# A change to a kernel

A Trainium2 kernel in Tile for eight cores. Each change is traced through the code before it is run; then its result is given, and at the end why.

## The inputs

From the reference program:

~~~python
D_MODEL = 1024
BATCH = 1
SEQ = 1024
DEPTH = 2
CHUNK = 64
Q_BLOCK = 128
N_MIXERS = 2
N_ATTN_LAYERS = (DEPTH + 1) // 2
N_RET_LAYERS = DEPTH // 2
DA_HEADS = 8
DA_HEAD_DIM = D_MODEL // (2 * DA_HEADS)
DA_V_DIM = 2 * DA_HEAD_DIM
DA_QK_WIDTH = 2 * DA_HEADS * DA_HEAD_DIM
DA_V_WIDTH = DA_HEADS * DA_V_DIM
DA_IN_WIDTH = 2 * DA_QK_WIDTH + 2 * DA_V_WIDTH
RET_HEADS = 4
RET_QK_DIM = D_MODEL // RET_HEADS
RET_V_DIM = 2 * RET_QK_DIM
RET_QK_WIDTH = RET_HEADS * RET_QK_DIM
RET_V_WIDTH = RET_HEADS * RET_V_DIM
RET_IN_WIDTH = 2 * RET_QK_WIDTH + 2 * RET_V_WIDTH
NORM_EPS = 1e-6
HEAD_NORM_EPS = 1e-5
kernel_name = "hybrid_diffattn_retention_streaming_block"
_drawn_inputs = setup_float32
def setup_float32(seed: int = 0) -> dict:
    key = jax.random.key(0)
    ks = jax.random.split(key, 16)
    D = D_MODEL
    nrm = jax.random.normal
    return {
        "x": nrm(ks[0], (BATCH, SEQ, D), jnp.float32),
        "c": nrm(ks[1], (BATCH, D), jnp.float32),
        "ada_w": nrm(ks[2], (DEPTH, D, 3 * D), jnp.float32) * (0.5 * D ** -0.5),
        "ada_b": nrm(ks[3], (DEPTH, 3 * D), jnp.float32) * 0.01,
        "pre_gain": 1.0 + 0.05 * nrm(ks[4], (DEPTH, D), jnp.float32),
        "post_gain": 1.0 + 0.05 * nrm(ks[5], (DEPTH, D), jnp.float32),
        "da_w_in": nrm(ks[6], (N_ATTN_LAYERS, D, DA_IN_WIDTH), jnp.float32) * D ** -0.5,
        "da_w_out": nrm(ks[7], (N_ATTN_LAYERS, DA_V_WIDTH, D), jnp.float32) * DA_V_WIDTH ** -0.5,
        "da_lambda_q1": 0.1 * nrm(ks[8], (N_ATTN_LAYERS, DA_HEAD_DIM), jnp.float32),
        "da_lambda_k1": 0.1 * nrm(ks[9], (N_ATTN_LAYERS, DA_HEAD_DIM), jnp.float32),
        "da_lambda_q2": 0.1 * nrm(ks[10], (N_ATTN_LAYERS, DA_HEAD_DIM), jnp.float32),
        "da_lambda_k2": 0.1 * nrm(ks[11], (N_ATTN_LAYERS, DA_HEAD_DIM), jnp.float32),
        "da_subln_gain": 1.0 + 0.05 * nrm(ks[12], (N_ATTN_LAYERS, DA_V_DIM), jnp.float32),
        "ret_w_in": nrm(ks[13], (N_RET_LAYERS, D, RET_IN_WIDTH), jnp.float32) * D ** -0.5,
        "ret_w_out": nrm(ks[14], (N_RET_LAYERS, RET_V_WIDTH, D), jnp.float32) * RET_V_WIDTH ** -0.5,
    }
def setup_float32(seed=0):
    import zlib
    import numpy as np
    out = dict(_drawn_inputs(seed))
    spreads = {}
    factors = {'ada_b': 2.814, 'da_lambda_k1': 8.0, 'da_lambda_q2': 8.0, 'da_subln_gain': 3.814}
    for name, (base, spread) in spreads.items():
        noise = np.random.default_rng([zlib.crc32(name.encode()), seed]).standard_normal(out[name].shape)
        drawn = base * np.exp(spread * noise) if base else spread * noise
        out[name] = __import__('jax').numpy.asarray(drawn.astype(out[name].dtype))
    for name, factor in factors.items():
        out[name] = (out[name] * factor).astype(out[name].dtype)
    return out
def setup_inputs():
    return {k: jnp.asarray(v).astype(jnp.bfloat16) for k, v in setup_float32(0).items()}
~~~

## The kernel

This version passes the check below.

~~~python
import numpy as np
import ml_dtypes
from concourse import mybir
import concourse.bass as bass
ALL = [list(range(8))]
BF = mybir.dt.bfloat16
F32 = mybir.dt.float32
AF = mybir.ActivationFunctionType
OP = mybir.AluOpType
AX = mybir.AxisListType
NEG = -1.0e30
def input_shard_spec():
    S = ("core_a", "core_b", "hbm")
    return {"ada_w": (None, None, S), "ada_b": (None, S)}
def _tables():
    bf = ml_dtypes.bfloat16
    i = np.arange(128)
    cb = np.zeros((8, 128, 256), np.float32)
    kaug = np.zeros((8, 2, 1024), np.float32)
    qaug = np.ones((2, 1024), np.float32)
    cf = np.zeros((8, 128, 256 + 32), np.float32)
    for c in range(8):
        slope = 2.0 ** -(c + 1)
        q, k = i[:, None], i[None, :]
        d = np.where(k > q, -2.0 * slope * (k - q), 0.0)
        d = np.where(k // 64 > q // 64, NEG, d)
        cb[c, :, 0:128] = d
        cb[c, :, 128:256] = d.T
        pos = np.arange(1024)
        kaug[c, 0] = slope * (pos & ~7)
        kaug[c, 1] = slope * (pos & 7)
        h, s = c // 2, c % 2
        lg = np.log(1.0 - 2.0 ** (-5.0 - h))
        u, f = i // 64, i % 64
        qrel = 128 * u + 64 * s + f
        for b in range(2):
            krel = 128 * b + i
            dist = np.abs(qrel[None, :] - krel[:, None])
            ok = (krel[:, None] // 64) <= (qrel[None, :] // 64)
            cf[c, :, b * 128:(b + 1) * 128] = np.where(ok, np.exp(lg * (dist - qrel[None, :])) / 16.0, 0.0)
        for kt in range(8):
            cf[c, :, 256 + kt] = np.exp(lg * (512 - 128 * kt - i)) / 16.0
            cf[c, :, 264 + kt] = np.exp(lg * (512 - 256 * (kt // 2)))
        for j in range(4):
            qs = np.exp(lg * (256 * j + qrel - 512))
            cf[c, :, 272 + j] = qs
            cf[c, :, 276 + j] = qs * qs / 512.0
    return cb.astype(bf), kaug.astype(bf), qaug.astype(bf), cf, np.eye(128).astype(bf)
class Hold:
    def __init__(self, make, slots):
        self.make, self.slots, self.readers, self.t, self.slot = make, slots, [], None, None
    def alloc(self, shape, dt=F32):
        self.t = self.make(self.slot, shape, dt)
        return self.t
class Sched:
    HOP, SELF = 0.2, 0.13
    def __init__(self):
        self.ops, self.names, self.count = [], [], {}
    def op(self, eng, fn, deps=(), rel=0.0, bonus=0.0, acq=()):
        deps = {d for d in deps if d is not None}
        self.ops.append([eng, fn, deps, rel, bonus, list(acq)])
        nm = fn.__name__
        self.count[nm] = self.count.get(nm, -1) + 1
        self.names.append(f"{nm}{self.count[nm]}")
        return len(self.ops) - 1
    def plan(self, t0=0.0, delta=0.0):
        n = len(self.ops)
        succ = [[] for _ in range(n)]
        for i, o in enumerate(self.ops):
            for d in o[2]:
                succ[d].append(i)
        level = [0.0] * n
        for i in reversed(range(n)):
            level[i] = min(self.ops[i][0].values()) + self.ops[i][4] + max([level[j] + self.HOP for j in succ[i]], default=0.0)
        free, end, where, owner = {}, {}, {}, {}
        left = [len(o[2]) for o in self.ops]
        ready = [i for i in range(n) if not left[i]]
        order = []
        while ready:
            cand = []
            for i in ready:
                eng, fn, deps, rel, _, acq = self.ops[i]
                pick = []
                for h in acq:
                    best = None
                    for sl in h.slots:
                        if sl in [p[1] for p in pick if p]:
                            continue
                        o = owner.get(sl)
                        if o is None:
                            f = 0.0
                        elif all(r in end for r in o.readers):
                            f = max(end[r] for r in o.readers) + self.HOP
                        else:
                            continue
                        if best is None or f < best[0]:
                            best = (f, sl)
                    pick.append(best)
                if any(p is None for p in pick):
                    continue
                for e, dur in eng.items():
                    st = max([rel, free.get(e, t0)] + [p[0] for p in pick])
                    for d in deps:
                        st = max(st, end[d] + (self.SELF if where[d] == e else self.HOP))
                    cand.append((st, -level[i], st + dur, i, e, dur, pick))
            m = min(cand, key=lambda c: c[:4])
            b = min((c for c in cand if c[4] == m[4] and c[0] <= m[0] + min(delta, delta * m[5])), key=lambda c: (c[1], c[0]))
            b = min((c for c in cand if c[3] == b[3]), key=lambda c: c[2])
            st, _, en, i, e, dur, pick = b
            ready.remove(i)
            end[i], where[i], free[e] = en, e, en
            for h, p in zip(self.ops[i][5], pick):
                owner[p[1]] = h
                h.slot = p[1]
            order.append((st, len(order), i, e))
            for j in succ[i]:
                left[j] -= 1
                if not left[j]:
                    ready.append(j)
        assert len(order) == n
        order.sort()
        self.order = order
        self.trace = [(st, end[i], e, self.ops[i][1].__name__) for st, _, i, e in order]
        return max(end.values())
    def run(self, t0=0.0, deltas=(0.0, 0.1, 0.2, 0.3)):
        best = min((self.plan(t0, d), d) for d in deltas)
        t_end = self.plan(t0, best[1])
        for _, _, i, e in self.order:
            self.ops[i][1](e)
        return t_end
def kernel(tc, ins, outs):
    nc = tc.nc
    x, out = ins["x"][0], outs[0][0]
    cb_np, kaug_np, qaug_np, cf_np, id_np = _tables()
    cb_d = nc.inline_tensor(cb_np, name="cb_tab")
    kaug_d = nc.inline_tensor(kaug_np, name="kaug_tab")
    qaug_d = nc.inline_tensor(qaug_np, name="qaug_tab")
    cf_d = nc.inline_tensor(cf_np, name="cf_tab")
    id_d = nc.inline_tensor(id_np, name="id_tab")
    pids = nc.sync.partition_id()
    chain = []
    def bulk(out_, in_, eng=None, lag=2):
        d = (eng or nc.sync).dma_start(out=out_, in_=in_)
        if len(chain) >= lag:
            tc.add_manual_dep(d.ins, chain[-lag].ins.name,
                              mybir.DependencyInfo(mybir.DependencyClass.Sync, mybir.DependencyReason.DATA),
                              reason="bulk order")
        chain.append(d)
        return d
    def after(d, p):
        tc.add_manual_dep(d.ins, p.ins.name,
                          mybir.DependencyInfo(mybir.DependencyClass.Sync, mybir.DependencyReason.DATA),
                          reason="order")
    class Strict:
        def __init__(self, eng):
            self.eng = eng
        def __getattr__(self, nm):
            f = getattr(self.eng, nm)
            def call(*a, **k):
                return tc.keep_in_program_order(f(*a, **k))
            return call
    PE, VE, SE, GE = Strict(nc.tensor), Strict(nc.vector), Strict(nc.scalar), Strict(nc.gpsimd)
    def act(out_, in_, fn, **kw):
        return SE.activation(out=out_, in_=in_, func=fn, **kw)
    def table(nm):
        tc.keep_in_program_order(nc.scalar.preload_act_table_set(nm))
    from contextlib import ExitStack
    with ExitStack() as top:
        cp = top.enter_context(tc.sbuf_pool(name="cp", bufs=1))
        wpool = top.enter_context(tc.sbuf_pool(name="wpool", bufs=1))
        lay0 = ExitStack()
        lp = lay0.enter_context(tc.sbuf_pool(name="lp", bufs=1))
        tp = lay0.enter_context(tc.sbuf_pool(name="tp", bufs=2))
        ps = lay0.enter_context(tc.psum_pool(name="ps", bufs=1))
        ada = [lp.tile([128, 8, 384], BF, name=f"ada{l}") for l in range(2)]
        rows = cp.tile([48, 128], BF, name="rows")
        ident = cp.tile([128, 128], BF, name="ident")
        lamrow = cp.tile([1, 4, 64], BF, name="lamrow")
        xs = lp.tile([128, 8, 1024], BF, name="xs")
        ws = lp.tile([128, 8, 512], BF, name="ws")
        wo0 = wpool.tile([128, 8, 1024], BF, name="wo0")
        wqk = wpool.tile([128, 8, 2048], BF, name="wqk", tag="wA")
        wv = wpool.tile([128, 8, 2048], BF, name="wv", tag="wB")
        crow = cp.tile([8, 128], BF, name="crow")
        brow = cp.tile([6, 128], BF, name="brow")
        xr = x.rearrange("(t p) d -> p t d", p=128)
        nc.sync.dma_start(out=crow[:], in_=ins["c"][0].rearrange("(t p) -> t p", p=128))
        nc.sync.dma_start(out=ident[:], in_=id_d[:, :])
        for i in range(2):
            nc.sync.dma_start(out=xs[:, i], in_=xr[:, i])
        nc.sync.dma_start(out=ada[0][:], in_=ins["ada_w"][0].rearrange("(t p) n -> p t n", p=128))
        nc.sync.dma_start(out=brow[:], in_=ins["ada_b"].rearrange("l (t p) -> (l t) p", p=128))
        for i in range(2, 4):
            nc.sync.dma_start(out=xs[:, i], in_=xr[:, i])
        nc.gpsimd.dma_start(out=rows[0:16], in_=ins["pre_gain"].rearrange("l (t p) -> (l t) p", p=128))
        nc.gpsimd.dma_start(out=rows[16:32], in_=ins["post_gain"].rearrange("l (t p) -> (l t) p", p=128))
        nc.gpsimd.dma_start(out=rows[32:33], in_=ins["da_subln_gain"][:, :])
        for i, nm in enumerate(["da_lambda_q1", "da_lambda_k1", "da_lambda_q2", "da_lambda_k2"]):
            nc.gpsimd.dma_start(out=lamrow[0:1, i], in_=ins[nm][:, :])
        table("natural_log_exp_and_others")
        qT = lp.tile([128, 2, 1024], BF, name="qT")
        kT = lp.tile([128, 2, 1024], BF, name="kT")
        onesf = cp.tile([1, 128], F32, name="onesf")
        eps5 = cp.tile([128, 1], F32, name="eps5")
        eps6 = cp.tile([128, 1], F32, name="eps6")
        VE.memset(eps6[:], 1e-6)
        VE.memset(eps5[:], 1e-5)
        VE.memset(onesf[:], 1.0)
        va = lp.tile([128, 8, 128], BF, name="va")
        sg = lp.tile([128, 8, 128], BF, name="sg")
        hT = lp.tile([128, 8, 1024], BF, name="hT")
        ss = cp.tile([128, 8], F32, name="ss")
        rr = cp.tile([128, 8], F32, name="rr")
        dg = lp.tile([128, 8, 128], BF, name="dg")
        ysend = lp.tile([128, 8, 128], BF, name="ysend")
        mh = cp.tile([128, 8], F32, name="mh")
        VE.memset(mh[:], -0.5)
        rT = ps.tile([128, 512], F32, name="rT", tag="t4", bufs=1)
        PE.matmul(rT[:, 0:8], lhsT=crow[:], rhs=ident[0:8, 0:8], start=True, stop=True)
        col = cp.tile([128, 33], F32, name="col")
        cc_ = cp.tile([128, 14], F32, name="cc_")
        sc_f = cp.tile([128, 8], F32, name="sc_f")
        scb = cp.tile([128, 8], BF, name="scb")
        VE.tensor_copy(cc_[:, 0:8], rT[:, 0:8])
        act(sc_f[:], cc_[:, 0:8], AF.Exp, scale=-1.0)
        VE.tensor_scalar(out=sc_f[:], in0=sc_f[:], scalar1=1.0, scalar2=None, op0=OP.add)
        VE.reciprocal(sc_f[:], sc_f[:])
        VE.tensor_tensor(out=scb[:], in0=sc_f[:], in1=cc_[:, 0:8], op=OP.mult)
        gc8 = cp.tile([128, 1], F32, name="gc8")
        def cols():
            rT2 = ps.tile([128, 512], F32, name="rT2", tag="t5", bufs=1)
            PE.matmul(rT2[:, 0:33], lhsT=rows[0:33], rhs=ident[0:33, 0:33], start=True, stop=True)
            VE.tensor_copy(col[:], rT2[:, 0:33])
            VE.tensor_scalar(out=gc8[:], in0=col[:, 32:33], scalar1=0.4, scalar2=None, op0=OP.mult)
        modc = [None, None]
        trig = [None, None]
        mps = {}
        def mod_mm(l):
            mp = ps.tile([128, 512], F32, name="mp", tag="t6", bufs=1)
            for i in range(3):
                for kt in range(8):
                    PE.matmul(mp[:, i:i + 1], lhsT=ada[l][:, kt, i * 128:(i + 1) * 128], rhs=scb[:, kt:kt + 1],
                              start=(kt == 0), stop=(kt == 7))
            mps[l] = mp
        def mod_add(l):
            ms = cp.tile([128, 3], F32, name=f"ms{l}")
            d = VE.tensor_tensor(out=ms[:], in0=mps[l][:, 0:3], in1=cc_[:, 8 + 3 * l:11 + 3 * l], op=OP.add)
            mps[l] = cp.tile([128, 8, 3], F32, name=f"mo{l}")
            return ms, d
        def mod_fin(l):
            mf = mps[l][:].rearrange("p a b -> p (a b)")
            A = cp.tile([128, 8], F32, name=f"A{l}")
            VE.scalar_tensor_tensor(out=A[:], in0=mf[:, 8:16], scalar=1.0, in1=col[:, 8 * l:8 * l + 8],
                                    op0=OP.add, op1=OP.mult)
            modc[l] = (mf, A)
        rT3 = ps.tile([128, 512], F32, name="rT3", tag="t7", bufs=1)
        sh = cp.tile([128, 2], F32, name="sh")
        def sq(t, c0=0, c1=1024, dst=None):
            dst = ss[:, t:t + 1] if dst is None else dst
            def squares(e):
                jk = tp.tile([128, 1024], BF, name="jk")
                if e == "A":
                    act(jk[:, c0:c1], xs[:, t, c0:c1], AF.Square, scale=1.0 / 32, accum_out=dst)
                else:
                    VE.tensor_tensor_reduce(out=jk[:, c0:c1], in0=xs[:, t, c0:c1], in1=xs[:, t, c0:c1], scale=1.0 / 1024, scalar=0.0,
                                            op0=OP.mult, op1=OP.add, accum_out=dst)
            return squares
        def rs_a(t, n):
            act(rr[:, t:t + n], ss[:, t:t + n], AF.Ln, bias=eps6[:])
            act(rr[:, t:t + n], rr[:, t:t + n], AF.Exp, scale=-0.5)
        def dgs(tt):
            VE.tensor_scalar(out=dg[:, tt], in0=ident[:], scalar1=rr[:, tt:tt + 1], scalar2=None, op0=OP.mult)
        sq(0)("A")
        sq(1)("V")
        rs_a(0, 2)
        dgs(0)
        dgs(1)
        mod_mm(0)
        PE.matmul(rT3[:, 0:6], lhsT=brow[:], rhs=ident[0:6, 0:6], start=True, stop=True)
        VE.tensor_copy(cc_[:, 8:14], rT3[:, 0:6])
        ms0, ms0_i = mod_add(0)
        with tc.collective(replica_groups=ALL, shared_outs=[mps[0][:]], sems=1) as cc:
            inc = cc.remote_dma_broadcast_einops(mps[0][:], ms0[:], remote_sem=cc.sems[0], repeat="R p f -> S p R f")
            cc.wait_inc(cc.sems[0], inc, acquire=[mps[0][:]])
        cols()
        lp_ = cp.tile([1, 2, 64], F32, name="lp_")
        le = cp.tile([1, 2], F32, name="le")
        nl1 = cp.tile([1, 1], F32, name="nl1")
        nlam = cp.tile([128, 1], F32, name="nlam")
        lr = lamrow[:].rearrange("p (a b) d -> p a b d", b=2)
        VE.tensor_tensor(out=lp_[:], in0=lr[:, :, 0], in1=lr[:, :, 1], op=OP.mult)
        VE.tensor_reduce(out=le[:], in_=lp_[:], axis=AX.X, op=OP.add)
        act(le[:], le[:], AF.Exp)
        VE.tensor_scalar(out=nl1[:], in0=le[:, 1:2], scalar1=le[:, 0:1], scalar2=-0.2, op0=OP.subtract, op1=OP.add)
        lps = ps.tile([128, 512], F32, name="lps", tag="t4", bufs=1)
        PE.matmul(lps[:, 0:1], lhsT=onesf[:], rhs=nl1[:], start=True, stop=True)
        VE.tensor_copy(nlam[:], lps[:, 0:1])
        sq(2)("A")
        sq(3, 0, 512, sh[:, 0:1])("A")
        sq(3, 512, 1024, sh[:, 1:2])("V")
        VE.tensor_tensor(out=ss[:, 3:4], in0=sh[:, 0:1], in1=sh[:, 1:2], op=OP.add)
        rs_a(2, 2)
        mod_fin(0)
        dgs(2)
        dgs(3)
        cb = cp.tile([128, 256], BF, name="cb")
        cf = cp.tile([128, 288], F32, name="cf")
        xown = cp.tile([128, 1024], BF, name="xown")
        wi = ins["da_w_in"][0].rearrange("(t p) (b n) -> p t b n", p=128, b=4)
        def ldw(b):
            return bulk(ws[:, :, b * 128:(b + 1) * 128], wi[:, :, b, bass.ds(pids * 128, 128)])
        def aug(c):
            d_ = nc.sync.dma_start(out=kT[64:66, c], in_=kaug_d[bass.ds(pids, 1)].rearrange("o p n -> (o p) n"))
            return d_
        after(aug(0), ms0_i)
        ldw(0)
        ldw(1)
        for i in range(4, 8):
            bulk(xs[:, i], xr[:, i], lag=4)
        aug(1)
        for c in range(2):
            nc.sync.dma_start(out=qT[64:66, c], in_=qaug_d[:, :])
        nc.sync.dma_start(out=cb[:], in_=cb_d[bass.ds(pids, 1)].rearrange("o p n -> (o p) n"))
        ldw(2)
        ldw(3)
        bulk(ada[1][:], ins["ada_w"][1].rearrange("(t p) n -> p t n", p=128))
        bulk(xown[:], x[bass.ds(pids * 128, 128), :], lag=3)
        bulk(cf[:], cf_d[bass.ds(pids, 1)].rearrange("o p n -> (o p) n"), lag=3)
        wo0r = ins["da_w_out"][0].rearrange("(t p) n -> p t n", p=128)
        for i in range(4):
            bulk(wo0[:, 2 * i:2 * i + 2], wo0r[:, 2 * i:2 * i + 2])
        wr = ins["ret_w_in"][0].rearrange("(t p) n -> p t n", p=128)
        for i in range(8):
            bulk(wqk[:, i], wr[:, i, 0:2048])
        for i in range(6):
            bulk(wv[:, i], wr[:, i, 2048:4096])
        sh0, A0 = modc[0][0], modc[0][1]
        S = Sched()
        MM = 0.0656
        def cA(w, aps=0, acc=0):
            return 0.052 + w * 0.000833 + 0.093 * (aps + acc)
        def cV(w, aps=0):
            return 0.065 + w * 0.00104 + 0.061 * aps
        def mk_ps(tag, shape, dt):
            if tag[0] == "s" and len(shape) == 2 and shape[1] <= 512:
                return ps.tile([128, 1024], dt, name="pb", tag=tag, bufs=1)[:, 0:shape[1]]
            if tag[0] == "s" and shape[1] * (shape[2] if len(shape) > 2 else 1) <= 512:
                return ps.tile([128, 1024], dt, name="pb", tag=tag, bufs=1)[:, 0:512].rearrange("p (a b) -> p a b", a=shape[1])
            return ps.tile(shape, dt, name="pb", tag=tag, bufs=1)
        ONE, TWO = ("t4", "t5", "t6", "t7"), ("s0", "s1")
        ANY = ONE + TWO
        def bank(slots=ONE):
            return Hold(mk_ps, slots)
        sbn = {"pm": 3, "dT": 2, "nm": 3, "sm": 3, "dgc": 2, "so": 8, "yb": 8, "th": 2}
        def sbuf(nm_):
            return Hold(lambda tag, shape, dt: tp.tile(shape, dt, name=tag, bufs=1), [f"{nm_}{i}" for i in range(sbn[nm_])])
        T0 = 19.2
        r_sq = [S.op({"A": cA(1024, 0, 1), "V": 1.145}, sq(t), rel=21.9 + 0.8 * (t - 4)) for t in range(4, 8)]
        def op_rs(t):
            def rstd(e):
                rs_a(t, 2)
            return rstd
        r_rs = [S.op({"A": 0.5}, op_rs(t), [r_sq[t - 4], r_sq[t - 3]]) for t in (4, 6)]
        def op_dg(t):
            def diag(e):
                dgs(t)
            return diag
        r_dg = [S.op({"V": 0.163}, op_dg(t), [r_rs[(t - 4) // 2]]) for t in range(4, 8)]
        o_hT = {}
        def add_tr(half, kt, names):
            h = bank(names)
            hs = slice(half * 512, (half + 1) * 512)
            def tmm(e):
                pt = h.alloc([128, 512])
                for j in range(4):
                    t = half * 4 + j
                    PE.matmul(pt[:, j * 128:(j + 1) * 128], lhsT=xs[:, t, kt * 128:(kt + 1) * 128], rhs=dg[:, t],
                              start=True, stop=True)
            def tev(e):
                if e == "V":
                    VE.tensor_scalar(out=hT[:, kt, hs], in0=h.t[:], scalar1=A0[:, kt:kt + 1], scalar2=sh0[:, kt:kt + 1],
                                     op0=OP.mult, op1=OP.add)
                else:
                    act(hT[:, kt, hs], h.t[:], AF.Identity, scale=A0[:, kt:kt + 1], bias=sh0[:, kt:kt + 1])
            a = S.op({"P": (4 * MM if half else 0.43)}, tmm, (r_dg if half else []), acq=[h])
            b = S.op({"A": cA(512, 2), "V": cV(512, 2)}, tev, [a])
            h.readers.append(b)
            o_hT[half, kt] = b
        o_q, o_k = {}, {}
        def add_qk(half, names):
            hs = slice(half * 512, (half + 1) * 512)
            for ct, dstT, scl, rec in ((0, qT, 0.125, o_q), (1, kT, 1.0, o_k)):
                h = bank(names)
                prev = None
                for k0 in range(0, 8, 2):
                    def mm(e, k0=k0, ct=ct, h=h):
                        pp = h.alloc([128, 512]) if k0 == 0 else h.t
                        for kt in (k0, k0 + 1):
                            PE.matmul(pp[:], lhsT=ws[:, kt, ct * 128:(ct + 1) * 128], rhs=hT[:, kt, hs],
                                      start=(kt == 0), stop=(kt == 7))
                    prev = S.op({"P": 8 * MM}, mm, [prev] + [o_hT[half, k_] for k_ in range(8)][0:(8 if half else k0 + 2)],
                                rel=(20.3, 21.8)[ct], acq=[h] if k0 == 0 else [])
                last = None
                for c in range(2):
                    def ev(e, c=c, h=h, dstT=dstT, scl=scl):
                        src = h.t[c * 64:(c + 1) * 64]
                        if e == "A":
                            act(dstT[0:64, c, hs], src, AF.Copy, scale=scl)
                        else:
                            VE.tensor_scalar(out=dstT[0:64, c, hs], in0=src, scalar1=scl, scalar2=None, op0=OP.mult)
                    last = S.op({"A": cA(512), "V": cV(512)}, ev, [prev, last])
                    h.readers.append(last)
                    rec[half, c] = last
        o_v, o_g = {}, {}
        def add_vg(tpair, names):
            h = bank(names)
            hth = sbuf("th")
            prev = None
            for j in range(2):
                t = 2 * tpair + j
                for k0 in range(0, 8, 2):
                    def mm(e, t=t, j=j, k0=k0):
                        pp = h.alloc([128, 2, 256]) if (j == 0 and k0 == 0) else h.t
                        for kt in (k0, k0 + 1):
                            PE.matmul(pp[:, j], lhsT=hT[:, kt, t * 128:(t + 1) * 128], rhs=ws[:, kt, 256:512],
                                      start=(kt == 0), stop=(kt == 7))
                    prev = S.op({"P": 4 * MM}, mm, [prev] + [o_hT[tpair // 2, k_] for k_ in range(8)],
                                rel=27.8, acq=[h] if prev is None else [])
            sl = slice(2 * tpair, 2 * tpair + 2)
            def tanh(e):
                th = hth.alloc([128, 2, 128], BF)
                act(th[:], h.t[:, :, 128:256], AF.Tanh, scale=0.5)
            def vcopy(e):
                act(va[:, sl], h.t[:, :, 0:128], AF.Copy)
            def gate(e):
                VE.scalar_tensor_tensor(out=sg[:, sl], in0=hth.t[:], scalar=1.0, in1=h.t[:, :, 128:256], op0=OP.add, op1=OP.mult)
            a = S.op({"A": cA(256)}, vcopy, [prev])
            b = S.op({"A": cA(256)}, tanh, [a], acq=[hth])
            c_ = S.op({"V": cV(256)}, gate, [b])
            h.readers += [a, b, c_]
            hth.readers.append(c_)
            for j in range(2):
                o_v[2 * tpair + j] = a
                o_g[2 * tpair + j] = c_
            tanhs.append(b)
        tanhs = []
        def add_modmm(names):
            h = bank(names)
            def mmm(e):
                mp = h.alloc([128, 512])
                for i in range(3):
                    for kt in range(8):
                        PE.matmul(mp[:, i:i + 1], lhsT=ada[1][:, kt, i * 128:(i + 1) * 128], rhs=scb[:, kt:kt + 1],
                                  start=(kt == 0), stop=(kt == 7))
            def madd(e):
                mps[1] = h.t
                msl[1] = mod_add(1)[0]
            a = S.op({"P": 0.65}, mmm, rel=36.0, acq=[h])
            a = S.op({"V": 0.07}, madd, [a])
            h.readers.append(a)
        msl = {}
        GP = {}
        def add_gp0(names):
            gc_ = cp.tile([128, 8], BF, name="gc0")
            GP[0] = cp.tile([128, 1024], BF, name="GP0")
            def gcol(e):
                VE.tensor_tensor(out=gc_[:], in0=modc[0][0][:, 16:24], in1=col[:, 16:24], op=OP.mult)
            a0 = S.op({"V": 0.08}, gcol, rel=T0)
            for hh in range(2):
                h = bank(names)
                def gmm(e, hh=hh, h=h):
                    gp = h.alloc([128, 512])
                    for j in range(4):
                        kt = hh * 4 + j
                        PE.matmul(gp[:, j * 128:(j + 1) * 128], lhsT=gc_[:, kt:kt + 1].broadcast_to([128, 128]), rhs=ident[:],
                                  start=True, stop=True)
                def gev(e, hh=hh, h=h):
                    dst = GP[0][:, hh * 512:(hh + 1) * 512]
                    if e == "A":
                        act(dst, h.t[:], AF.Copy)
                    else:
                        VE.tensor_copy(dst, h.t[:])
                a = S.op({"P": 4 * MM}, gmm, [a0], acq=[h])
                a = S.op({"A": cA(512), "V": cV(512)}, gev, [a])
                h.readers.append(a)
        dqk = cb[:, 0:128]
        o_tab = [None]
        o_ys = []
        def add_tile(t, dn, on, yn, last):
            n = (t + 1) * 128
            nch = (n + 511) // 512
            half = t // 4
            hnm, hsm, hpm, hdg = sbuf("nm"), sbuf("sm"), sbuf("pm"), sbuf("dgc")
            wide = t >= 4
            sc_h = [bank(TWO)] if not wide else [bank(TWO), bank(TWO)]
            def view(c):
                return sc_h[c].t if wide else sc_h[0].t[:, c]
            mms, mxs, exs = [], [], []
            for c in range(2):
                hh = sc_h[c] if wide else sc_h[0]
                def smm(e, c=c, hh=hh):
                    if wide:
                        hh.alloc([128, 1024])
                    elif c == 0:
                        hh.alloc([128, 2, 512])
                    v = view(c)
                    for o in range(0, n, 512):
                        w = min(512, n - o)
                        PE.matmul(v[:, o:o + w], lhsT=qT[0:66, c, t * 128:(t + 1) * 128], rhs=kT[0:66, c, o:o + w],
                                  start=True, stop=(o + w != n))
                    PE.matmul(v[:, n - 128:n], lhsT=ident[:], rhs=dqk, start=False, stop=True)
                deps = [o_q[half, c]] + [o_k[x_, c] for x_ in range(half + 1)] + ([] if (wide or c == 0) else [mms[0]])
                mms.append(S.op({"P": (t + 2) * MM}, smm, deps, acq=[hh] if (wide or c == 0) else []))
            def mx(c):
                def rowmax(e):
                    if c in (0, None):
                        hnm.alloc([128, 2])
                    if c is None:
                        VE.tensor_reduce(out=hnm.t[:], in_=sc_h[0].t[:, :, 0:n], axis=AX.X, op=OP.max, negate=True)
                    else:
                        VE.tensor_reduce(out=hnm.t[:, c:c + 1], in_=view(c)[:, 0:n], axis=AX.X, op=OP.max, negate=True)
                return rowmax
            if wide:
                a = S.op({"V": cV(n)}, mx(0), [mms[0]], acq=[hnm])
                mxs = [a, S.op({"V": cV(n)}, mx(1), [mms[1], a])]
            else:
                mxs = [S.op({"V": cV(2 * n)}, mx(None), mms, acq=[hnm])] * 2
            for c in range(2):
                def ex(e, c=c):
                    if c == 0:
                        hpm.alloc([128, 2, 1024], BF)
                        hsm.alloc([128, 2])
                    act(hpm.t[:, c, 0:n], view(c)[:, 0:n], AF.Exp, bias=hnm.t[:, c:c + 1], accum_out=hsm.t[:, c:c + 1])
                exs.append(S.op({"A": cA(n, 1, 1)}, ex, [mxs[c]] + ([] if c == 0 else [exs[0]]), acq=[hpm, hsm] if c == 0 else []))
                (sc_h[c] if wide else sc_h[0]).readers.append(exs[c])
                hnm.readers.append(exs[c])
            def rcp(e):
                VE.reciprocal(hsm.t[:], hsm.t[:])
            def dgc0(e):
                hdg.alloc([128, 2, 128], BF)
                (VE if e == "V" else GE).tensor_scalar(out=hdg.t[:, 0], in0=ident[:], scalar1=hsm.t[:, 0:1], scalar2=None, op0=OP.mult)
            def dgc1(e):
                (VE if e == "V" else GE).tensor_scalar(out=hdg.t[:, 1], in0=ident[:], scalar1=hsm.t[:, 1:2], scalar2=nlam[:],
                                                       op0=OP.mult, op1=OP.mult)
            rc = S.op({"V": 0.081}, rcp, exs)
            rc0 = S.op({"V": 0.163, "G": 0.6}, dgc0, [rc], acq=[hdg])
            rc1 = S.op({"V": 0.223, "G": 0.66}, dgc1, [rc, rc0])
            hsm.readers += [rc0, rc1]
            hdT = sbuf("dT")
            evs = []
            for k0 in range(0, t + 1, 4):
                k1 = min(t + 1, k0 + 4)
                h = bank(dn)
                def tmm(e, k0=k0, k1=k1, h=h):
                    pd = h.alloc([128, 4, 128])
                    for kt in range(k0, k1):
                        for c in range(2):
                            PE.matmul(pd[:, kt - k0], lhsT=hpm.t[:, c, kt * 128:(kt + 1) * 128], rhs=hdg.t[:, c],
                                      start=(c == 0), stop=(c == 1))
                def dev(e, k0=k0, k1=k1, h=h):
                    if k0 == 0:
                        hdT.alloc([128, 8, 128], BF)
                    if e == "A":
                        act(hdT.t[:, k0:k1], h.t[:, 0:k1 - k0], AF.Copy)
                    else:
                        VE.tensor_copy(hdT.t[:, k0:k1], h.t[:, 0:k1 - k0])
                w = (k1 - k0) * 128
                a = S.op({"P": 2 * (k1 - k0) * MM}, tmm, [rc0, rc1], acq=[h] + ([hdT] if k0 == 0 else []))
                hpm.readers.append(a)
                hdg.readers.append(a)
                b = S.op({"A": cA(w), "V": cV(w)}, dev, [a] + ([] if k0 == 0 else [evs[-1]]))
                h.readers.append(b)
                evs.append(b)
            ha = bank(on)
            prev = None
            for k0 in range(0, t + 1, 4):
                k1 = min(t + 1, k0 + 4)
                def amm(e, k0=k0, k1=k1):
                    av = ha.alloc([128, 128]) if k0 == 0 else ha.t
                    for kt in range(k0, k1):
                        PE.matmul(av[:], lhsT=hdT.t[:, kt], rhs=va[:, kt], start=(kt == 0), stop=(kt == t))
                prev = S.op({"P": (k1 - k0) * MM}, amm, [prev] + evs + [o_v[kt] for kt in range(t + 1)], acq=[ha] if k0 == 0 else [])
                hdT.readers.append(prev)
            hso = sbuf("so")
            def asq(e):
                hso.alloc([128, 1])
                jk2 = tp.tile([128, 128], BF, name="jk2", bufs=1)
                act(jk2[:], ha.t[:], AF.Square, scale=128.0 ** -0.5, accum_out=hso.t[:])
            a = S.op({"A": cA(128, 0, 1)}, asq, [prev], acq=[hso])
            if last:
                def rst(e):
                    act(hso.t[:], hso.t[:], AF.Ln, bias=eps5[:])
                    act(hso.t[:], hso.t[:], AF.Exp, scale=-0.5)
                a = S.op({"A": 0.5}, rst, [a, o_tab[0]])
            else:
                def rst(e):
                    GE.tensor_scalar(out=hso.t[:], in0=hso.t[:], scalar1=1e-5, scalar2=None, op0=OP.add)
                    GE.tensor_tensor(out=hso.t[:], in0=hso.t[:], in1=mh[:, 0:1], op=OP.pow)
                a = S.op({"G": 0.8}, rst, [a])
            hyb = sbuf("yb")
            def ybm(e):
                hyb.alloc([128, 128], BF)
                VE.scalar_tensor_tensor(out=hyb.t[:], in0=ha.t[:], scalar=hso.t[:], in1=sg[:, t], op0=OP.mult, op1=OP.mult)
            a = S.op({"V": cV(128, 1)}, ybm, [a, o_g[t]], acq=[hyb])
            ha.readers.append(a)
            hso.readers.append(a)
            hy = bank(yn)
            def ytr(e):
                hy.alloc([128, 128])
                PE.matmul(hy.t[:], lhsT=hyb.t[:], rhs=ident[:], start=True, stop=True)
            a = S.op({"P": MM}, ytr, [a], acq=[hy])
            hyb.readers.append(a)
            def yev(e):
                if e == "V":
                    VE.tensor_scalar(out=ysend[:, t], in0=hy.t[:], scalar1=gc8[:], scalar2=None, op0=OP.mult)
                else:
                    act(ysend[:, t], hy.t[:], AF.Copy, scale=gc8[:])
            a = S.op({"A": cA(128, 1), "V": cV(128, 1)}, yev, [a])
            hy.readers.append(a)
            o_ys.append(a)
        for kt in range(8):
            add_tr(0, kt, ANY)
        add_qk(0, ANY)
        for kt in range(8):
            add_tr(1, kt, ANY)
        add_qk(1, ANY)
        for tp_ in range(4):
            add_vg(tp_, ONE)
        add_modmm(ONE)
        add_gp0(ONE)
        def tload(e):
            table("natural_log_exp_and_others")
        o_tab[0] = S.op({"A": 1.3}, tload, tanhs)
        for t in (1, 2, 3, 7, 6, 5, 4, 0):
            add_tile(t, ONE, ONE, ONE, t in (4, 0))
        t_end = S.run(T0)
        ms1 = msl[1]
        table("abs_reciprocal_sqrt_and_small")
        def warm(pool, tag, bufs, n):
            wm = pool.tile([128, 512], F32, name="wm", tag=tag, bufs=bufs)
            for _ in range(n):
                PE.matmul(wm[:], lhsT=ident[:], rhs=hT[:, 0, 0:512] if pool is ps else wo0[:, 0, 0:512], start=True, stop=True)
        yT = cp.tile([128, 8, 128], BF, name="yT")
        with tc.collective(replica_groups=ALL, shared_outs=[yT[:], mps[1][:]], sems=2) as cc:
            inc = cc.remote_dma_broadcast_einops(yT[:], ysend[:], remote_sem=cc.sems[0], rearrange="R p S f -> S p R f")
            ytrig = cc.last_trigger
            inc1 = cc.remote_dma_broadcast_einops(mps[1][:], ms1[:], remote_sem=cc.sems[1], repeat="R p f -> S p R f")
            cc.wait_inc(cc.sems[0], inc, acquire=[yT[:]])
            cc.wait_inc(cc.sems[1], inc1, acquire=[mps[1][:]])
        for i in range(6, 8):
            d = bulk(wv[:, i], wr[:, i, 2048:4096])
            after(d, ytrig)
        def gate_rows(l, alloc):
            gc_ = cp.tile([128, 8], BF, name=f"gc{l}")
            VE.tensor_tensor(out=gc_[:], in0=modc[l][0][:, 16:24], in1=col[:, 16 + 8 * l:24 + 8 * l], op=OP.mult)
            gt = cp.tile([128, 1024], BF, name=f"GP{l}")
            for hh in range(2):
                gp = alloc()
                for j in range(4):
                    kt = hh * 4 + j
                    PE.matmul(gp[:, j * 128:(j + 1) * 128], lhsT=gc_[:, kt:kt + 1].broadcast_to([128, 128]), rhs=ident[:],
                              start=True, stop=True)
                if hh == 0:
                    act(gt[:, hh * 512:(hh + 1) * 512], gp[:], AF.Copy)
                else:
                    VE.tensor_copy(gt[:, hh * 512:(hh + 1) * 512], gp[:])
            GP[l] = gt
        jx = tp.tile([128, 1024], BF, name="jk")
        xx = cp.tile([128, 1], F32, name="xx")
        act(jx[:], xown[:], AF.Square, scale=1.0 / 32, accum_out=xx[:])
        VE.tensor_scalar(out=xx[:], in0=xx[:], scalar1=1e-6, scalar2=None, op0=OP.add)
        warm(ps, "t4", 1, 6)
        lay0.close()
        lay1 = ExitStack()
        mp_ = lay1.enter_context(tc.sbuf_pool(name="mp", bufs=1, reuse_waits="tile"))
        wg = mp_.tile([128, 8, 2048], BF, name="wg")
        for i in range(8):
            bulk(wg[:, i], wr[:, i, 4096:6144])
        x1 = mp_.tile([128, 1024], F32, name="x1")
        h1T = cp.tile([128, 8, 128], BF, name="h1T")
        CH = ((0, 512), (512, 384), (896, 128))
        def out_proj(psy, lhs, w, nk, l, ux):
            u_ = mp_.tile([128, 1024], BF, name=f"u{l}")
            sa = cp.tile([128, 3, 3], F32, name=f"sa{l}")
            pre = cp.tile([128, 3], F32, name=f"pre{l}")
            jk3 = mp_.tile([128, 512], BF, name="jk3", bufs=2)
            jk4 = mp_.tile([128, 512], BF, name="jk4", bufs=2)
            r_ = cp.tile([128, 1], F32, name=f"r_{l}")
            nq = 1 if ux is None else 3
            for i, (c0, cw) in enumerate(CH):
                yp = psy.tile([128, 512], F32, name=f"yps{i}")
                sl = slice(c0, c0 + cw)
                for kt in range(nk):
                    PE.matmul(yp[:, 0:cw], lhsT=lhs(kt), rhs=w[:, kt, sl], start=(kt == 0), stop=(kt == nk - 1))
                act(jk3[:, 0:cw], yp[:, 0:cw], AF.Square, scale=1.0 / 32, accum_out=sa[:, 0, i:i + 1])
                if i == 2:
                    act(r_[:], sa[:, 0, 2:3], AF.Abs_reciprocal_sqrt, bias=pre[:, 0:1])
                VE.tensor_tensor(out=u_[:, sl], in0=yp[:, 0:cw], in1=GP[l][:, sl], op=OP.mult)
                if ux is not None:
                    act(jk3[:, 0:cw], u_[:, sl], AF.Square, scale=1.0 / 32, accum_out=sa[:, 1, i:i + 1])
                    VE.tensor_tensor_reduce(out=jk4[:, 0:cw], in0=u_[:, sl], in1=ux[:, sl], scale=1.0 / 512, scalar=0.0,
                                            op0=OP.mult, op1=OP.add, accum_out=sa[:, 2, i:i + 1])
                if i == 1:
                    VE.tensor_tensor(out=pre[:, 0:nq], in0=sa[:, 0:nq, 0], in1=sa[:, 0:nq, 1], op=OP.add)
                    VE.tensor_scalar(out=pre[:, 0:1], in0=pre[:, 0:1], scalar1=1e-6, scalar2=None, op0=OP.add)
            return u_, sa, pre, r_
        with tc.psum_pool(name="ps1", bufs=1, reuse_waits="tile") as ps1:
            u0_, sa0, pre0, r0 = out_proj(ps1, lambda kt: yT[:, kt], wo0, 8, 0, xown)
            warm(ps1, "wm", 1, 8)
            mod_fin(1)
            at = cp.tile([128, 2], F32, name="at")
            r1 = cp.tile([128, 1], F32, name="r1")
            dg1 = cp.tile([128, 2, 128], BF, name="dg1")
            VE.tensor_tensor(out=at[:, 1:2], in0=sa0[:, 2, 2:3], in1=pre0[:, 2:3], op=OP.add)
            act(at[:, 0:1], sa0[:, 1, 2:3], AF.Identity, bias=pre0[:, 1:2])
            act(at[:, 0:1], at[:, 0:1], AF.Identity, scale=r0[:], bias=at[:, 1:2])
            act(r1[:], at[:, 0:1], AF.Abs_reciprocal_sqrt, scale=r0[:], bias=xx[:])
            VE.tensor_scalar(out=dg1[:, 0], in0=ident[:], scalar1=r1[:], scalar2=None, op0=OP.mult)
            VE.tensor_scalar(out=dg1[:, 1], in0=ident[:], scalar1=r1[:], scalar2=r0[:], op0=OP.mult, op1=OP.mult)
            for hh in range(4):
                tpz = ps1.tile([128, 2, 128], F32, name="tpz", bufs=4)
                for w_ in range(2):
                    for j in range(2):
                        kt = hh * 2 + j
                        PE.matmul(tpz[:, j], lhsT=(xown if w_ == 0 else u0_)[:, kt * 128:(kt + 1) * 128], rhs=dg1[:, w_],
                                  start=(w_ == 0 and j == 0), stop=(w_ == 1), skip_group_check=True)
                for j in range(2):
                    kt = hh * 2 + j
                    if hh % 2 == 1:
                        VE.tensor_scalar(out=h1T[:, kt], in0=tpz[:, j], scalar1=modc[1][1][:, kt:kt + 1],
                                         scalar2=modc[1][0][:, kt:kt + 1], op0=OP.mult, op1=OP.add)
                    else:
                        act(h1T[:, kt], tpz[:, j], AF.Identity, scale=modc[1][1][:, kt:kt + 1], bias=modc[1][0][:, kt:kt + 1])
        qs_ = mp_.tile([128, 8, 2, 64], BF, name="qs_")
        ks_ = mp_.tile([128, 8, 2, 128], BF, name="ks_")
        vs_ = mp_.tile([128, 8, 512], BF, name="vs_")
        qr = mp_.tile([128, 8, 2, 64], BF, name="qr")
        kr = mp_.tile([128, 8, 2, 128], BF, name="kr")
        vr = mp_.tile([128, 8, 512], BF, name="vr")
        sgT = mp_.tile([128, 4, 4, 128], BF, name="sgT")
        osend = mp_.tile([128, 8, 4, 64], BF, name="osend")
        orecv = mp_.tile([128, 8, 4, 64], BF, name="orecv")
        pTt = [mp_.tile([128, 4 - kt // 2, 128], BF, name=f"pTt{kt}") for kt in range(8)]
        def a2a(dst, src, pat):
            with tc.collective(replica_groups=ALL, shared_outs=[dst[:]], sems=1) as cc:
                inc = cc.remote_dma_broadcast_einops(dst[:], src[:], remote_sem=cc.sems[0], rearrange=pat)
                t_ = cc.last_trigger
                cc.wait_inc(cc.sems[0], inc, acquire=[dst[:]])
            return t_
        with tc.psum_pool(name="ps2", bufs=1, reuse_waits="tile") as ps2:
            for hp in range(2):
                pq = ps2.tile([128, 4, 128], F32, name="pq", bufs=2)
                for j in range(4):
                    ct = hp * 4 + j
                    for kt in range(8):
                        PE.matmul(pq[:, j], lhsT=wqk[:, kt, ct * 128:(ct + 1) * 128], rhs=h1T[:, kt],
                                         start=(kt == 0), stop=(kt == 7))
                for hh in range(2):
                    h = hp * 2 + hh
                    o_ap = qs_[:, 2 * h:2 * h + 2].rearrange("p s a f -> p a s f")
                    i_ap = pq[:, 2 * hh:2 * hh + 2].rearrange("p a (s f) -> p a s f", s=2)
                    if hh == 0:
                        VE.tensor_copy(o_ap, i_ap)
                    else:
                        act(o_ap, i_ap, AF.Copy)
            for hp in range(2):
                pq = ps2.tile([128, 4, 128], F32, name="pq", bufs=2)
                for j in range(4):
                    ct = 8 + hp * 4 + j
                    for kt in range(8):
                        PE.matmul(pq[:, j], lhsT=wqk[:, kt, ct * 128:(ct + 1) * 128], rhs=h1T[:, kt],
                                         start=(kt == 0), stop=(kt == 7))
                for hh in range(2):
                    h = hp * 2 + hh
                    VE.tensor_copy(ks_[:, 2 * h], pq[:, 2 * hh:2 * hh + 2])
                    act(ks_[:, 2 * h + 1], pq[:, 2 * hh:2 * hh + 2], AF.Copy)
            a2a(qr, qs_, "R p S a f -> S p R a f")
            a2a(kr, ks_, "R p S a f -> S p R a f")
            gate_rows(1, lambda: ps2.tile([128, 512], F32, name="pq", bufs=2))
            for i in range(2):
                sl = slice(i * 512, (i + 1) * 512)
                VE.scalar_tensor_tensor(out=x1[:, sl], in0=u0_[:, sl], scalar=r0[:], in1=xown[:, sl],
                                               op0=OP.mult, op1=OP.add)
            for h in range(4):
                pv = ps2.tile([128, 512], F32, name="pq", bufs=2)
                for kt in range(8):
                    PE.matmul(pv[:], lhsT=h1T[:, kt], rhs=wv[:, kt, h * 512:(h + 1) * 512],
                                     start=(kt == 0), stop=(kt == 7))
                VE.tensor_copy(vs_[:, 2 * h], pv[:])
                act(vs_[:, 2 * h + 1], pv[:], AF.Copy)
            vtrig = a2a(vr, vs_, "R p S f -> S p R f")
            wo1 = wpool.tile([128, 16, 1024], BF, name="wo1", tag="wA")
            wo1r = ins["ret_w_out"][0].rearrange("(t p) n -> p t n", p=128)
            for i in range(16):
                d = bulk(wo1[:, i:i + 1], wo1r[:, i:i + 1])
                if i == 0:
                    after(d, vtrig)
            def gproj(h):
                pg = ps2.tile([128, 4, 128], F32, name="pq", bufs=2)
                for j in range(4):
                    ct = h * 4 + j
                    for kt in range(8):
                        PE.matmul(pg[:, j], lhsT=wg[:, kt, ct * 128:(ct + 1) * 128], rhs=h1T[:, kt],
                                         start=(kt == 0), stop=(kt == 7))
                act(sgT[:, h], pg[:], AF.Silu)
            def rscore(kt):
                j0 = kt // 2
                n = 4 - j0
                st = ps2.tile([128, 4, 128], F32, name="st", bufs=2)
                for a in range(2):
                    PE.matmul(st[:, 0:n], lhsT=kr[:, kt, a], rhs=qr[:, 2 * j0:8, a], start=(a == 0), stop=(a == 1))
                b = kt % 2
                VE.scalar_tensor_tensor(out=pTt[kt][:, 0], in0=st[:, 0], scalar=cf[:, 264 + kt:265 + kt],
                                               in1=cf[:, b * 128:(b + 1) * 128], op0=OP.mult, op1=OP.mult)
                if n > 1:
                    VE.tensor_scalar(out=pTt[kt][:, 1:n], in0=st[:, 1:n], scalar1=cf[:, 256 + kt:257 + kt], scalar2=None, op0=OP.mult)
            gproj(0)
            gproj(1)
            for kt in range(4):
                rscore(kt)
            gproj(2)
            for kt in range(4, 8):
                rscore(kt)
            gproj(3)
            table("abs_reciprocal_sqrt_and_small")
            s4 = cp.tile([128, 4, 2], F32, name="s4")
            def rvalues(j):
                nh = 2 if j == 3 else 1
                w_ = 512 // nh
                jk5 = mp_.tile([128, 512], BF, name="jk5", bufs=2)
                o_ = mp_.tile([128, 512], BF, name="o_", bufs=2)
                for hf in range(nh):
                    op_ = ps2.tile([128, 512], F32, name="op", bufs=4)
                    cs = slice(hf * w_, (hf + 1) * w_)
                    for kt in range(2 * j + 2):
                        PE.matmul(op_[:, 0:w_], lhsT=pTt[kt][:, j - kt // 2], rhs=vr[:, kt, cs], start=(kt == 0), stop=(kt == 2 * j + 1))
                    act(jk5[:, cs], op_[:, 0:w_], AF.Square, accum_out=s4[:, j, hf:hf + 1])
                    VE.tensor_copy(o_[:, cs], op_[:, 0:w_])
                rt = mp_.tile([128, 1], F32, name="rt", bufs=2)
                b5 = eps5
                if nh == 2:
                    b5 = mp_.tile([128, 1], F32, name="b5")
                    act(b5[:], s4[:, j, 0:1], AF.Identity, scale=cf[:, 276 + j:277 + j], bias=eps5[:])
                act(rt[:], s4[:, j, nh - 1:nh], AF.Abs_reciprocal_sqrt, scale=cf[:, 276 + j:277 + j], bias=b5[:])
                dgj = mp_.tile([128, 128], BF, name="dgj", bufs=2)
                VE.tensor_scalar(out=dgj[:], in0=ident[:], scalar1=rt[:], scalar2=cf[:, 272 + j:273 + j], op0=OP.mult, op1=OP.mult)
                return o_, dgj
            def rout(j, o_, dgj):
                for eh in range(2):
                    ot = ps2.tile([128, 2, 128], F32, name="st", bufs=2)
                    for et in range(2):
                        PE.matmul(ot[:, et], lhsT=o_[:, (2 * eh + et) * 128:(2 * eh + et + 1) * 128], rhs=dgj[:], start=True, stop=True)
                    dst = osend[:, 2 * j:2 * j + 2, 2 * eh:2 * eh + 2].rearrange("p u e f -> p e u f")
                    srcv = ot[:].rearrange("p e (u f) -> p e u f", u=2)
                    if eh == 0:
                        act(dst, srcv, AF.Copy)
                    else:
                        VE.tensor_copy(dst, srcv)
            prev = None
            for j in range(4):
                cur = rvalues(j)
                if prev is not None:
                    rout(j - 1, *prev)
                prev = cur
            warm(ps2, "pq", 2, 4)
            rout(3, *prev)
            warm(ps2, "pq", 2, 10)
        a2a(orecv, osend, "R p S e f -> S p R e f")
        y2 = mp_.tile([128, 4, 4, 128], BF, name="y2")
        orv = orecv[:].rearrange("p (h s) e f -> p h s e f", s=2)
        for h in range(4):
            VE.tensor_tensor(out=y2[:, h].rearrange("p e (s f) -> p s e f", s=2), in0=orv[:, h],
                                    in1=sgT[:, h].rearrange("p e (s f) -> p s e f", s=2), op=OP.mult)
        with tc.psum_pool(name="ps4", bufs=1, reuse_waits="tile") as ps4:
            fin = mp_.tile([128, 1024], BF, name="fin")
            u1_, _sa, _pre, rf = out_proj(ps4, lambda kt: y2[:, kt // 4, kt % 4], wo1, 16, 1, None)
            for i in range(2):
                sl = slice(i * 512, (i + 1) * 512)
                VE.scalar_tensor_tensor(out=fin[:, sl], in0=u1_[:, sl], scalar=rf[:], in1=x1[:, sl], op0=OP.mult, op1=OP.add)
        allx = wpool.tile([128, 8, 1024], BF, name="allx", tag="wB")
        with tc.collective(replica_groups=ALL, shared_outs=[allx[:]], sems=1) as cc:
            inc = cc.remote_dma_broadcast_einops(allx[:], fin[:], remote_sem=cc.sems[0], repeat="R p f -> S p R f")
            cc.wait_inc(cc.sems[0], inc, acquire=[allx[:]])
        nc.sync.dma_start(out=out.rearrange("(r p) d -> p r d", p=128), in_=allx[:])
        lay1.close()
~~~

## The check

Each version is built for the chip and then run in the instruction-level simulator with its race detector on. The run must end, and the outputs must be finite and agree with the reference within bounds. A version can fail by a data race, a semaphore race, a deadlock, NaN or inf, wrong values, a read of memory that it has not written, or a refusal by the build. The simulator fills memory that was never written with NaN and refuses most reads of bytes that still belong to an earlier tile. Tile gives a tile its slot at its first write; tiles of one tag take their slots in the order in which the code first writes them, while other ready work may be reordered; a deadlock over slots is found when the kernel is built. The race detector takes semaphore waits and drains, with what follows from them, as order. Queue order serves between TensorE's matmuls and transposes, except in the row-tile case below; on another engine it does not order a compute instruction's write after an earlier compute instruction's read, whatever the distance. It also counts as data races, when nothing orders them, two engines on one PSUM bank and 32-partition quadrant, reads included; two matmuls from different row tiles of one tiling mode into one bank and quadrant; and two Pool instructions in which different Q7 cores both read or both write the same 16 partitions, the cores being counted from each operand's start partition. A wait on an engine's compute instruction covers its earlier compute instructions. Most reads of SBUF or PSUM bytes last written under another tensor's name are refused, padding included.

## Change 1, to the kernel above

~~~diff
--- before.py
+++ after.py
@@ -2,6 +2,7 @@
 import ml_dtypes
 from concourse import mybir
 import concourse.bass as bass
+from concourse.libnrt import PhysicalAddress, get_dma_mask_from_physical, logical_to_physical_core_id
 ALL = [list(range(8))]
 BF = mybir.dt.bfloat16
 F32 = mybir.dt.float32
@@ -877,9 +878,20 @@
             for i in range(2):
                 sl = slice(i * 512, (i + 1) * 512)
                 VE.scalar_tensor_tensor(out=fin[:, sl], in0=u1_[:, sl], scalar=rf[:], in1=x1[:, sl], op0=OP.mult, op1=OP.add)
-        allx = wpool.tile([128, 8, 1024], BF, name="allx", tag="wB")
-        with tc.collective(replica_groups=ALL, shared_outs=[allx[:]], sems=1) as cc:
-            inc = cc.remote_dma_broadcast_einops(allx[:], fin[:], remote_sem=cc.sems[0], repeat="R p f -> S p R f")
-            cc.wait_inc(cc.sems[0], inc, acquire=[allx[:]])
-        nc.sync.dma_start(out=out.rearrange("(r p) d -> p r d", p=128), in_=allx[:])
+        allx = wpool.tile([128, 8, 2, 512], BF, name="allx", tag="wB")
+        with tc.collective(replica_groups=ALL, shared_outs=[allx[:]], sems=2) as cc:
+            for arm in tc.SwitchCoreId([mybir.EngineType.Pool], n=128):
+                me = arm.logical % 8
+                base = arm.logical - me
+                phys = [logical_to_physical_core_id(base + r, arm.node_id_4) for r in range(8)]
+                to = PhysicalAddress.from_phys(phys[0], node_id=arm.node_id_4)
+                for i in range(2):
+                    cc.remote_dma(allx[:, me, i], fin[:, i * 512:(i + 1) * 512], remote_sem=cc.sems[i], pid=to.pnc, routing_id=to.rid,
+                                  dma_engine_mask=get_dma_mask_from_physical(phys[me], phys[0]))
+                if me == 0:
+                    for i in range(2):
+                        cc.wait_inc(cc.sems[i], sum(bin(get_dma_mask_from_physical(p, phys[0])).count("1") for p in phys),
+                                    acquire=[allx[:, :, i]])
+        for i in range(2):
+            nc.sync.dma_start(out=out.rearrange("(r p) d -> p r d", p=128)[:, :, i * 512:(i + 1) * 512], in_=allx[:, :, i])
         lay1.close()
~~~

### Trace

1. The diff, in order.
   - Hunk 1 imports `PhysicalAddress`, `get_dma_mask_from_physical` and `logical_to_physical_core_id`.
   - Hunk 2a reshapes `allx` from `[128, 8, 1024]` to `[128, 8, 2, 512]`, with the same tag `wB`, pool and dtype.
   - Hunk 2b gives the last collective `sems=2` and replaces the einops broadcast by a Pool `SwitchCoreId` of 128 arms. Each arm has two `remote_dma` calls addressed to `phys[0]`, and `wait_inc` only under `if me == 0`.
   - Hunk 2c replaces the one output DMA by two, one per column half. They stand outside the switch, so every core issues them.

2. Shape and space. The old `allx` is 8*1024*2 = 16384 bytes per partition, and the new one is 8*2*512*2 = 16384. The slot `wB` was sized by `wv`, 8*2048*2 = 32768 bytes. There is no growth, and the tag still hands over from `wv` to `allx` in code order.

3. Addresses of the sends. For `me = 0`, `allx[:, 0, 0]` is bytes 0 to 1023 of each partition and `allx[:, 0, 1]` is 1024 to 2047. For `me = 3` they start at 6144 and 7168. For `me = 7` the last is 15360 to 16383. Sixteen pieces of 1 KiB tile the 16 KiB exactly, with no overlap between senders. The source `fin[:, i * 512:(i + 1) * 512]` is [128, 512], as is the destination, both bf16 in SBUF.

4. Is `fin` complete before a send reads it? Two `VE.scalar_tensor_tensor` instructions write `fin` in halves, and the sends name `fin`. The switch depends on both writers through that tile, as the broadcast did. An arm is a discrete unit; what that does to the start of the first half is a matter of time only.

5. Destination free on core 0? A sender writes bytes of core 0 that held `wv`. Core 0's last readers of `wv` are the matmuls `rhs=wv[:, kt, h * 512:(h + 1) * 512]`. Every sender's `fin` needs `y2`, which needs `orecv`. Core 0 sends its part of `orecv` only after its `rvalues`, which read `vr`, and `vr` takes core 0's own `vs_`, copied from those matmuls. This chain puts the `wv` reads behind the sends. The collective also names `shared_outs=[allx[:]]`, as before. The suspicion of an overwrite of live weights does not hold.

6. Semaphore counts. On core 0, `sems[0]` gets one send from each of eight cores for half 0, and `sems[1]` the same for half 1. The wait value is the sum over `phys` of set bits in `get_dma_mask_from_physical(p, phys[0])`, the same function and arguments that make each sender's mask. The count fits one increment per engine in the mask. The exact increment of `remote_dma` is not printed; the Trainium skill, on its DMA page, describes completion as one strongly ordered +1 from each participating engine. The two halves have separate semaphores, so one half's increments cannot meet the other's wait. Is the wait full? All eight senders are counted, core 0's self-send included, so a pass of `sems[0]` covers bytes of all eight.

7. Cores 1 to 7. For `me = 1` the arm issues two `remote_dma` calls whose `pid=to.pnc, routing_id=to.rid` come from `phys[0]`. Nothing in that arm is addressed to core 1. For `me = 0` both sends go to core 0. For `me = 7` it is the same. So no sender in any arm writes the `allx` of cores 1 to 7. The removed line with `repeat="R p f -> S p R f"` is what delivered `fin` to every core, and its removal takes the local wait with it, since the new `wait_inc` runs only where `me == 0`.

8. What do the output DMAs read there? `nc.sync.dma_start(out=..., in_=allx[:, :, i])` stands in a Python loop outside the switch and carries no core condition. On core 1, i = 0, it reads bytes 0 to 1023, 2048 to 3071, up to 14336 to 15359 of the `wB` slot, and i = 1 reads the rest.
   - Who wrote those bytes on core 1 last? The loads `bulk(wv[:, i], wr[:, i, 2048:4096])` for i = 0 to 7 filled the slot's 32768 bytes.
   - 16384 bytes of `allx` lie over rows `wv[:, 0]` to `wv[:, 3]`.
   - No local instruction between writes `allx`; the only names of it are the remote sends and the `acquire` in core 0's arm.

9. Could `shared_outs=[allx[:]]` count as a write on core 1? It declares the tile so that its slot is taken and peers may write it; no line puts data there. The arm with `acquire=[allx[:, :, i]]` is not executed on core 1. At run time the bytes still hold `ret_w_in` weights last written under the name `wv`. A read under the name `allx` is a read of data of an earlier tile. Even with that refusal absent, cores 1 to 7 would store weights as `out`.

10. Is there an order problem before that? On core 1 the output DMA waits at most for the switch, which ends after issuing two sends, and no semaphore wait there hangs. Core 1 reaches the output DMA without any wait on other cores, so the bad read does not depend on a schedule.

11. Output layout on core 0. The destination `[:, :, i * 512:(i + 1) * 512]` is [128, 8, 512] and `allx[:, :, i]` is [128, 8, 512]. Runs are 1024 bytes, so each engine gets about 64, far under the 65,535 that the Trainium skill gives for the DMA queues. The two halves write disjoint columns of `out`. Core 0 would be correct.

12. Weighing. Space, counts, layout and core 0's data close. The remaining fault is certain on cores 1 to 7: `allx` is read with no write by anyone, over bytes of `wv`. It should be met as a refused read at the first output DMA on one of those cores; wrong values come only behind that. The chance of a pass rests on the unseen possibility that only core 0's run and output count, or that the declared output is taken as written.

Verdict before the run: it reads memory that it has not written, or goes out of bounds (chance of passing: 20 in 100).

### Result

The version read memory that it had not written, or went out of bounds.

~~~text
concourse.bass_interp.WorkerFailure: Worker process crashed during simulation: 2 (exit code 1), 8 (exit code 1)
Worker 2 raised RuntimeError: Attempt to read data for sbuf tensor allx_1694 (id: 189) accessed memory that's potentially conflicting with
- wv_120 (line 184, id: 15)
(The other workers' errors are in this exception's `raised`, and on stderr.)
~~~

## Trying a fix

Steps 7 to 9 found it: tensor allx_1694 (id 189) is read over bytes of wv_120 (line 184, id 15). Workers 2 and 8 crashed; only worker 2's error is printed. Every core stores `out`, so every core must receive both halves and wait; addressing only `phys[0]` is the fault.

~~~diff
--- before.py
+++ after.py
@@ -885,12 +885,12 @@
                 base = arm.logical - me
                 phys = [logical_to_physical_core_id(base + r, arm.node_id_4) for r in range(8)]
-                to = PhysicalAddress.from_phys(phys[0], node_id=arm.node_id_4)
                 for i in range(2):
-                    cc.remote_dma(allx[:, me, i], fin[:, i * 512:(i + 1) * 512], remote_sem=cc.sems[i], pid=to.pnc, routing_id=to.rid,
-                                  dma_engine_mask=get_dma_mask_from_physical(phys[me], phys[0]))
-                if me == 0:
-                    for i in range(2):
-                        cc.wait_inc(cc.sems[i], sum(bin(get_dma_mask_from_physical(p, phys[0])).count("1") for p in phys),
-                                    acquire=[allx[:, :, i]])
+                    for r in range(8):
+                        to = PhysicalAddress.from_phys(phys[r], node_id=arm.node_id_4)
+                        cc.remote_dma(allx[:, me, i], fin[:, i * 512:(i + 1) * 512], remote_sem=cc.sems[i], pid=to.pnc, routing_id=to.rid,
+                                      dma_engine_mask=get_dma_mask_from_physical(phys[me], phys[r]))
+                for i in range(2):
+                    cc.wait_inc(cc.sems[i], sum(bin(get_dma_mask_from_physical(p, phys[me])).count("1") for p in phys),
+                                acquire=[allx[:, :, i]])
         for i in range(2):
             nc.sync.dma_start(out=out.rearrange("(r p) d -> p r d", p=128)[:, :, i * 512:(i + 1) * 512], in_=allx[:, :, i])
~~~

Each arm now sends both halves to all eight cores, and each core's count sums the masks of its eight senders, so each output DMA waits for bytes written as `allx`. The `orecv` chain of step 5 applies to every receiver. The new risks are sixteen sends per arm and the increment of `remote_dma`, which the first fault kept untested. If masks differ between pairs, the join waits for the largest total, padded elsewhere. A pass is somewhat more likely than not. Chance of passing: 66 in 100.

The patched version passed the check.

The pass confirms that `allx` is written on every core before the stores, with the mask counts accepted; it was not run on a chip. The patch cures the fault. It gives up the delivery to core 0 alone and keeps explicit sends and separate halves. In the first try, "so every core must receive both halves" is too strong: a core condition on both stores would also remove the read, though no run tested it. Its "the join waits for the largest total" is loose: the join pads the counts, and it is the output DMA after it that waits for the largest total.

## Why change 1 failed

The rule comes from the check: most reads of SBUF or PSUM bytes last written under another tensor's name are refused. Before the change, `repeat="R p f -> S p R f"` wrote all of `allx` on all eight cores, and each core's output DMA waited for the count that stood for those bytes. A wait count that the join pads supplies order but no data.

On a chip (not run) the read would return old weights without a fault, and core 0's data would be unaffected. By the code only the checker objects, unless the other cores' `out` is used.

The trace in hindsight. The verdict before the run was right, and by the true cause: steps 7 and 8 decided it.

Step 7, "takes the local wait with it", is false: `wait_inc` is a declaration, and a read after the join waits on every core for the largest count, which the join supplies by padding. Step 10, "waits at most for the switch" and "without any wait on other cores", is false too: the output DMA waits for the counts of `sems`, which core 1's own padding supplies, and the `fin` that core 1 sends already needed its peers' parts of `orecv`. Its conclusion stands, since no schedule brings a writer. Step 8, "the only names of it are the remote sends and the `acquire`", is false: `shared_outs=[allx[:]]` names it too, as step 9 admits.

The byte offsets, the four `wv` rows and the 64 runs per engine recount correctly. Step 5, "puts the `wv` reads behind the sends", has the order reversed: its chain puts the sends behind core 0's `wv` reads, which is what its conclusion needs. Step 6 left open one increment per mask bit; the patched version keeps that formula for each receiver, and the simulator accepts it. Step 9's doubt is settled: `shared_outs` does not count as a write here. Step 12's doubt, whether only core 0's output counts, is not settled by the patched version, since it delivers the result to all eight cores.

To carry over. When a broadcast becomes a send to one core, check every later read of the destination on the other cores: each needs a write on that core under that tile's name, local or sent by a peer, or a core condition. A declared `shared_outs` or a padded wait count supplies no data.
